# Hand-synchronised pool-mixer, DeepNorm and SwiGLU trunk with weight folding and split float32r matmuls

A Trainium2 kernel in raw Bass, reviewed for correctness before it was run.

## The reference

~~~python
import math
import jax, jax.numpy as jnp
from jax import lax
import numpy as np
D_MODEL = 1024
BATCH = 1
SEQ = 2048
DEPTH = 1
CHUNK = 64
N_META = 16
N_MIXERS = 3
POOL_WINDOWS = (2, 4, 8, 16)
N_POOL_GROUPS = len(POOL_WINDOWS)
POOL_GROUP = D_MODEL // N_POOL_GROUPS
N_HEADS = 8
HEAD_DIM = D_MODEL // N_HEADS
KV_LATENT = D_MODEL // 4
IDX_HEADS = 8
IDX_DIM = 64
TOPK_MAX = 256
Q_BLOCK = 128
CONV_WIDTH = 3
D_FF = -(-8 * D_MODEL // (3 * 256)) * 256
B_PROJ = D_MODEL + KV_LATENT + IDX_HEADS * IDX_DIM + IDX_DIM + IDX_HEADS
ALPHA = (2.0 * DEPTH) ** 0.25
BETA = (8.0 * DEPTH) ** -0.25
LN_EPS = 1e-5
kernel_name = "hybrid_pool_dsa_shortconv_deepnorm_trunk"
def _n_of_kind(kind):
    return (DEPTH - kind + N_MIXERS - 1) // N_MIXERS
def _chunk_ids(t):
    pos = jnp.arange(t)
    return jnp.where(pos < N_META, 0, 1 + (pos - N_META) // CHUNK)
def layer_norm(x, g, b):
    xf = x.astype(jnp.float32)
    mu = jnp.mean(xf, axis=-1, keepdims=True)
    var = jnp.mean(jnp.square(xf - mu), axis=-1, keepdims=True)
    y = (xf - mu) * lax.rsqrt(var + LN_EPS) * g.astype(jnp.float32) + b.astype(jnp.float32)
    return y.astype(x.dtype)
def swiglu_ffn(x, w_gu, w_down):
    gate, up = jnp.split(x @ w_gu, 2, axis=-1)
    return (jax.nn.silu(gate) * up) @ w_down
def pool_mixer(x, w_in, w_group, scale, w_out):
    b, t, _ = x.shape
    u = (x @ w_in).reshape(b, t, N_POOL_GROUPS, POOL_GROUP)
    cs = jnp.cumsum(u.astype(jnp.float32), axis=1)
    cs = jnp.pad(cs, ((0, 0), (1, 0), (0, 0), (0, 0)))
    hi = jnp.arange(t) + 1
    pooled = []
    for g, w in enumerate(POOL_WINDOWS):
        lo = jnp.maximum(hi - w, 0)
        win = cs[:, hi, g] - cs[:, lo, g]
        pooled.append(win / (hi - lo).astype(jnp.float32)[None, :, None])
    pooled = jnp.stack(pooled, axis=2).astype(x.dtype)
    y = jnp.einsum('btgc,gce->btge', pooled - u, w_group).reshape(b, t, D_MODEL)
    return (y * scale) @ w_out
def short_conv_mixer(x, w_in, conv_w, w_out):
    t = x.shape[1]
    bg, cg, hv = jnp.split(x @ w_in, 3, axis=-1)
    z = jnp.pad(cg * hv, ((0, 0), (CONV_WIDTH - 1, 0), (0, 0)))
    conv = sum(z[:, k:k + t] * conv_w[k] for k in range(CONV_WIDTH))
    return (bg * conv) @ w_out
def dsa_mixer(x, n_keys, w_in, w_uk, w_uv, w_out):
    b, t, _ = x.shape
    topk = min(TOPK_MAX, n_keys // 4)
    proj = x @ w_in
    o = 0
    q = proj[..., o:o + D_MODEL].reshape(b, t, N_HEADS, HEAD_DIM); o += D_MODEL
    c_kv = proj[..., o:o + KV_LATENT]; o += KV_LATENT
    q_idx = proj[..., o:o + IDX_HEADS * IDX_DIM].reshape(b, t, IDX_HEADS, IDX_DIM); o += IDX_HEADS * IDX_DIM
    k_idx = proj[..., o:o + IDX_DIM].astype(jnp.float32); o += IDX_DIM
    w_idx = proj[..., o:o + IDX_HEADS]
    nblk = -(-t // Q_BLOCK)
    tp = nblk * Q_BLOCK
    cid_all = _chunk_ids(tp)
    cid_k = cid_all[:t]
    def to_blocks(a):
        a = jnp.pad(a, [(0, 0), (0, tp - t)] + [(0, 0)] * (a.ndim - 2))
        return jnp.moveaxis(a.reshape(b, nblk, Q_BLOCK, *a.shape[2:]), 1, 0)
    def attend_block(args):
        qb, qib, wib, cq = args
        s = jnp.einsum('bqhd,bsd->bqhs', qib.astype(jnp.float32), k_idx)
        score = jnp.einsum('bqhs,bqh->bqs', jax.nn.relu(s), wib.astype(jnp.float32))
        allowed = cid_k[None, :] <= cq[:, None]
        score = jnp.where(allowed[None], score, -jnp.inf)
        top_val, top_idx = lax.top_k(score, topk)
        valid = top_val > -jnp.inf
        kv_sel = jax.vmap(lambda c, i: c[i])(c_kv, top_idx)
        q_lat = jnp.einsum('bqhd,hdl->bqhl', qb, w_uk)
        logits = jnp.einsum('bqhl,bqkl->bqhk', q_lat, kv_sel).astype(jnp.float32)
        logits = jnp.where(valid[:, :, None, :], logits * (HEAD_DIM ** -0.5), -jnp.inf)
        p = jax.nn.softmax(logits, axis=-1).astype(kv_sel.dtype)
        return jnp.einsum('bqhk,bqkl->bqhl', p, kv_sel)
    ctx = lax.map(attend_block, (to_blocks(q), to_blocks(q_idx), to_blocks(w_idx),
                                 cid_all.reshape(nblk, Q_BLOCK)))
    ctx = jnp.moveaxis(ctx, 0, 1).reshape(b, tp, N_HEADS, KV_LATENT)[:, :t]
    out = jnp.einsum('bthl,hld->bthd', ctx, w_uv).reshape(b, t, D_MODEL)
    return out @ w_out
def setup_inputs(seed: int = 0) -> dict:
    key = jax.random.key(seed)
    ks = iter(jax.random.split(key, 32))
    n_a, n_b, n_c = _n_of_kind(0), _n_of_kind(1), _n_of_kind(2)
    def nrm(shape, scale):
        return jax.random.normal(next(ks), shape, jnp.float32) * scale
    def near_one(shape):
        return 1.0 + nrm(shape, 0.02)
    d = D_MODEL
    return {
        "x": nrm((BATCH, SEQ, d), 1.0),
        "meta": nrm((N_META, d), 1.0),
        "a_w_in": nrm((n_a, d, d), d ** -0.5),
        "a_w_group": nrm((n_a, N_POOL_GROUPS, POOL_GROUP, POOL_GROUP), POOL_GROUP ** -0.5),
        "a_scale": near_one((n_a, d)),
        "a_w_out": nrm((n_a, d, d), BETA * d ** -0.5),
        "b_w_in": nrm((n_b, d, B_PROJ), d ** -0.5),
        "b_w_uk": nrm((n_b, N_HEADS, HEAD_DIM, KV_LATENT), HEAD_DIM ** -0.5),
        "b_w_uv": nrm((n_b, N_HEADS, KV_LATENT, HEAD_DIM), KV_LATENT ** -0.5),
        "b_w_out": nrm((n_b, d, d), BETA * d ** -0.5),
        "c_w_in": nrm((n_c, d, 3 * d), d ** -0.5),
        "c_conv": nrm((n_c, CONV_WIDTH, d), CONV_WIDTH ** -0.5),
        "c_w_out": nrm((n_c, d, d), BETA * d ** -0.5),
        "ln_mix_g": near_one((DEPTH, d)),
        "ln_mix_b": nrm((DEPTH, d), 0.02),
        "ffn_w_gu": nrm((DEPTH, d, 2 * D_FF), d ** -0.5),
        "ffn_w_down": nrm((DEPTH, D_FF, d), BETA * D_FF ** -0.5),
        "ln_ffn_g": near_one((DEPTH, d)),
        "ln_ffn_b": nrm((DEPTH, d), 0.02),
    }
def reference(x, meta, a_w_in, a_w_group, a_scale, a_w_out, b_w_in, b_w_uk, b_w_uv,
              b_w_out, c_w_in, c_conv, c_w_out, ln_mix_g, ln_mix_b, ffn_w_gu,
              ffn_w_down, ln_ffn_g, ln_ffn_b):
    b, seq, d = x.shape
    h = jnp.concatenate([jnp.broadcast_to(meta[None].astype(x.dtype), (b, N_META, d)), x], axis=1)
    for i in range(DEPTH):
        kind, j = i % N_MIXERS, i // N_MIXERS
        if kind == 0:
            m = pool_mixer(h, a_w_in[j], a_w_group[j], a_scale[j], a_w_out[j])
        elif kind == 1:
            m = dsa_mixer(h, seq, b_w_in[j], b_w_uk[j], b_w_uv[j], b_w_out[j])
        else:
            m = short_conv_mixer(h, c_w_in[j], c_conv[j], c_w_out[j])
        h = layer_norm(ALPHA * h + m, ln_mix_g[i], ln_mix_b[i])
        h = layer_norm(ALPHA * h + swiglu_ffn(h, ffn_w_gu[i], ffn_w_down[i]), ln_ffn_g[i], ln_ffn_b[i])
    return h[:, N_META:]
_drawn_inputs = setup_inputs
def setup_inputs(seed=0):
    import zlib
    import numpy as np
    out = dict(_drawn_inputs(seed))
    spreads = {}
    factors = {'meta': 8.0, 'a_scale': 6.832, 'ln_mix_b': 2.743, 'ln_ffn_g': 2.882, 'ln_ffn_b': 2.903}
    for name, (base, spread) in spreads.items():
        noise = np.random.default_rng([zlib.crc32(name.encode()), seed]).standard_normal(out[name].shape)
        drawn = base * np.exp(spread * noise) if base else spread * noise
        out[name] = __import__('jax').numpy.asarray(drawn.astype(out[name].dtype))
    for name, factor in factors.items():
        out[name] = (out[name] * factor).astype(out[name].dtype)
    return out
~~~

## The kernel

A first version; none has passed the check yet.

The kernel computes the depth-one trunk: pool mixer, layer norm, SwiGLU FFN, layer norm. It first folds `w_group`, `scale`, `1/w` and `w_out` into one matrix in `fold_dram`. It then streams 256-column weight chunks through two `raw`/`split` slots. Each fp32 operand is split into a float32r high and low part and multiplied in three passes, while transposes of the next token tile and of finished output tiles are slipped between matmuls. Five engines run their own loops over four 512-token blocks and are tied together only by counted semaphores.

~~~python
import math
from contextlib import ExitStack
import concourse.bass as bass
from concourse import mybir
F32 = mybir.dt.float32
F32R = mybir.dt.float32r
ALU = mybir.AluOpType
ACT = mybir.ActivationFunctionType
P = 128
TOK = 512
CW = 256
WINDOWS = (2, 4, 8, 16)
GROUPS = len(WINDOWS)
EPS = 1e-5
ALPHA = 2.0 ** 0.25
H = max(WINDOWS)
def trunk(nc, x, meta, w_in, w_group, scale, w_out, mix_g, mix_b, w_gu, w_down, ffn_g, ffn_b, out,
          fold_dram, h_dram):
    SEQ, D = x.shape
    N_META = meta.shape[0]
    FF = w_down.shape[0]
    KT = D // P
    FT = FF // P
    BLOCKS = SEQ // TOK
    TT = TOK // P
    PAIRS = D // CW
    JF = FF // CW
    DN = -(-FT // KT)
    KS = [min(KT, FT - KT * t) for t in range(DN)]
    assert KT == 8 and PAIRS == GROUPS == TT and N_META == H and D // GROUPS == CW
    MIX0 = GROUPS
    FFN0 = MIX0 + 2 * PAIRS * BLOCKS
    PER_FFN = 2 * JF + PAIRS * DN
    assert MIX0 % 2 == 0 and FFN0 % 2 == 0 and PER_FFN % 2 == 0
    def c_in(b, i):
        return b * (2 * PAIRS) + (MIX0 + i)
    def c_mix(b, i):
        return b * (2 * PAIRS) + (MIX0 + PAIRS + i)
    def c_gu(b, j, up):
        return b * PER_FFN + j * 2 + (FFN0 + up)
    def c_dn(b, p, t):
        return b * PER_FFN + (FFN0 + 2 * JF + DN * p + t)
    TURN0 = GROUPS + 2
    def turn_x(b):
        return b * (2 * TT) + TURN0
    x_rows = x.rearrange("(n p) d -> p n d", p=P)
    h_rows = h_dram.rearrange("(n p) d -> p n d", p=P)
    out_rows = out.rearrange("(n p) d -> p n d", p=P)
    win_v = w_in.rearrange("(k p) n -> p k n", p=P)
    wgu_v = w_gu.rearrange("(k p) n -> p k n", p=P)
    wdn_v = w_down.rearrange("(k p) n -> p k n", p=P)
    wout_v = w_out.rearrange("(k p) n -> p k n", p=P)
    fold_v = fold_dram.rearrange("(k p) n -> p k n", p=P)
    group_v = w_group.rearrange("g (t p) e -> p (g t) e", p=P)
    with ExitStack() as ctx:
        def sb(name, shape, dt=F32):
            return ctx.enter_context(nc.sbuf_tensor(name, shape, dt))
        def sem(name):
            return ctx.enter_context(nc.semaphore(name))
        act_base = -(-nc.sbuf_base // 32) * 32
        act_sb = sb("act_sb", [P, FT, 2, TOK], F32R)
        assert nc.sbuf_base == act_base + FT * 2 * TOK * 4
        spare = act_base + (KT + 2 * GROUPS) * 2 * TOK * 4
        sums = [nc.alloc_sbuf_tensor_at(f"sums{n}", [P, 2, H + TOK], F32, offset=spare + n * 2 * (H + TOK) * 4)
                for n in range(2)]
        fold_st = nc.alloc_sbuf_tensor_at("fold_st", [P, 2, 2, D], F32, offset=spare)
        assert spare + 4 * D * 4 <= act_base + FT * 2 * TOK * 4
        mov = sb("mov", [P, KT, 2, TOK], F32R)
        split = sb("split", [P, 2, 2, KT * CW], F32R)
        raw = sb("raw", [P, 2, KT * CW])
        z = sb("z", [P, TT, D])
        nat = sb("nat", [P, 2, D])
        gb = sb("gb", [P, 2, D])
        stage = sb("stage", [P, 2, H + TOK])
        hist = sb("hist", [P, KT, H])
        meta_t = sb("meta_t", [P, KT, 2, N_META], F32R)
        ident = sb("ident", [P, P])
        scale_sb = sb("scale_sb", [P, KT])
        stats = sb("stats", [P, TT, PAIRS, 6])
        mv = sb("mv", [P, TT, 2])
        var_eps = sb("var_eps", [P, TT])
        rstd = sb("rstd", [P, TT])
        minus_half = sb("minus_half", [P, TT])
        acc = ctx.enter_context(nc.psum_tensor("acc", [P, 4, TOK], F32))
        turn = ctx.enter_context(nc.psum_tensor("turn", [P, 2, TOK], F32))
        back = ctx.enter_context(nc.psum_tensor("back", [P, 2, TOK], F32))
        raw_landed = [sem("raw_landed0"), sem("raw_landed1")]
        nat_landed = [sem("nat_landed0"), sem("nat_landed1")]
        z_landed = sem("z_landed")
        group_landed = sem("group_landed")
        meta_landed = sem("meta_landed")
        scale_landed = sem("scale_landed")
        gb_landed = sem("gb_landed")
        fold_stored = [sem("fold_stored0"), sem("fold_stored1")]
        rows_stored = sem("rows_stored")
        ident_zero = sem("ident_zero")
        ident_ready = sem("ident_ready")
        half_ready = sem("half_ready")
        raw_scaled = sem("raw_scaled")
        w_hi_ready = sem("w_hi_ready")
        w_lo_ready = sem("w_lo_ready")
        chunk_done = sem("chunk_done")
        fold_a_staged = sem("fold_a_staged")
        fold_b_staged = sem("fold_b_staged")
        turn_done = sem("turn_done")
        turn_hi_ready = sem("turn_hi_ready")
        turn_lo_ready = sem("turn_lo_ready")
        meta_u_done = sem("meta_u_done")
        meta_u_taken = sem("meta_u_taken")
        u_staged = sem("u_staged")
        pool_link = sem("pool_link")
        d_ready = sem("d_ready")
        d_hi_ready = sem("d_hi_ready")
        d_lo_ready = sem("d_lo_ready")
        y_staged = sem("y_staged")
        back_done = sem("back_done")
        added = sem("added")
        silu_done = sem("silu_done")
        a_ready = sem("a_ready")
        a_hi_ready = sem("a_hi_ready")
        a_lo_ready = sem("a_lo_ready")
        stats_done = sem("stats_done")
        aggr_done = sem("aggr_done")
        var_ready = sem("var_ready")
        rstd_ready = sem("rstd_ready")
        centered = sem("centered")
        ln_applied = sem("ln_applied")
        block = ctx.enter_context(nc.Block())
        def pair(c2):
            return acc[:, 2 * c2:2 * c2 + 2, :]
        def staged():
            return stage[:, :, H:H + TOK]
        def f32(ap):
            return ap.bitcast(F32)
        @block.sync
        def _(sp):
            def load_chunk(c, slot, src, width=CW):
                if not (isinstance(c, int) and c < 2):
                    sp.wait_ge(w_lo_ready, c - 1)
                k = src.shape[1]
                dst = raw[:, slot, 0:k * width].rearrange("p (k n) -> p k n", n=width)
                sp.dma_start(dst, src).then_inc(raw_landed[slot], 16)
            def load_nat(rows, m, slot, tile):
                if not (isinstance(m, int) and m < 2):
                    sp.wait_ge(turn_done, m * 2 + (TURN0 - 2))
                sp.dma_start(nat[:, slot, :], rows[:, bass.ds(tile, 1), :].rearrange("p a d -> p (a d)")
                             ).then_inc(nat_landed[slot], 16)
            def load_z(rows, stage_no, b):
                if not (isinstance(stage_no, int) and stage_no == 0):
                    sp.wait_ge(rows_stored, stage_no * (16 * TT))
                sp.dma_start(z[:], rows[:, bass.ds(b * TT, TT), :]).then_inc(z_landed, 16)
            def store_rows(rows, stage_no, b, j):
                sp.wait_ge(ln_applied, stage_no * TT + (j + 1))
                sp.dma_start(rows[:, bass.ds(b * TT + j, 1), :].rearrange("p a d -> p (a d)"),
                             z[:, j, :]).then_inc(rows_stored, 16)
            def fold_chunk(g):
                load_chunk(g, g % 2, wout_v[:, 2 * g:2 * g + 2, :], D)
            def in_chunk(b, i):
                g = GROUPS - 1 - i
                load_chunk(c_in(b, i), i % 2, win_v[:, :, g * CW:(g + 1) * CW])
            def mix_chunk(b, i):
                load_chunk(c_mix(b, i), i % 2, fold_v[:, :, i * CW:(i + 1) * CW])
            def store_fold(g):
                sp.wait_ge(fold_a_staged, g + 1)
                sp.wait_ge(fold_b_staged, g + 1)
                row = 2 * (GROUPS - 1 - g)
                for t in range(2):
                    sp.dma_start(fold_v[:, row + t, :], fold_st[:, g % 2, t, :]).then_inc(fold_stored[g % 2], 16)
            sp.dma_start(z[:, 0:2, :].rearrange("p a (b e) -> p (a b) e", e=CW), group_v).then_inc(group_landed, 16)
            sp.dma_start(scale_sb[:], scale).then_inc(scale_landed, 16)
            fold_chunk(0)
            sp.dma_start(z[0:N_META, 2, :], meta).then_inc(meta_landed, 16)
            fold_chunk(1)
            load_nat(x_rows, 0, 0, 0)
            fold_chunk(2)
            load_nat(x_rows, 1, 1, 1)
            fold_chunk(3)
            load_nat(x_rows, 2, 0, 2)
            in_chunk(0, 0)
            store_fold(0)
            load_nat(x_rows, 3, 1, 3)
            in_chunk(0, 1)
            store_fold(1)
            for n, v in enumerate((mix_g, mix_b)):
                sp.dma_start(gb[:, n, :], v.partition_broadcast(P)).then_inc(gb_landed, 16)
            in_chunk(0, 2)
            store_fold(2)
            in_chunk(0, 3)
            store_fold(3)
            sp.wait_ge(turn_done, TURN0)
            load_z(x_rows, 0, 0)
            for n in range(2):
                sp.wait_ge(fold_stored[n], 16 * GROUPS)
            def next_nat(b, i, last):
                if last:
                    if i == 0:
                        sp.wait_ge(rows_stored, 16 * TT)
                    load_nat(h_rows, BLOCKS * TT + i, i % 2, i)
                else:
                    load_nat(x_rows, (b + 1) * TT + i, i % 2, (b + 1) * TT + i)
            def mixer_block(b, first=False, last=False):
                if not first:
                    for i in range(PAIRS):
                        in_chunk(b, i)
                    for j in range(1):
                        store_rows(h_rows, b - 1, b - 1, j)
                mix_chunk(b, 0)
                next_nat(b, 0, last)
                mix_chunk(b, 1)
                next_nat(b, 1, last)
                if not first:
                    store_rows(h_rows, b - 1, b - 1, 1)
                mix_chunk(b, 2)
                if not first:
                    store_rows(h_rows, b - 1, b - 1, 2)
                    store_rows(h_rows, b - 1, b - 1, 3)
                    load_z(x_rows, b, b)
                next_nat(b, 2, last)
                mix_chunk(b, 3)
                next_nat(b, 3, last)
            mixer_block(0, first=True)
            with sp.Fori(1, BLOCKS - 1) as b:
                mixer_block(b)
            mixer_block(BLOCKS - 1, last=True)
            def gu_chunks(b, j):
                for up in range(2):
                    load_chunk(c_gu(b, j, up), up, wgu_v[:, :, bass.ds(j * CW + up * FF, CW)])
            def ffn_block(b, first=False, last=False):
                rows, row_b = (h_rows, BLOCKS - 1) if first else (out_rows, b - 1)
                gu_chunks(b, 0)
                for j in range(1, 1 + TT):
                    gu_chunks(b, j)
                    store_rows(rows, b + (BLOCKS - 1), row_b, j - 1)
                if first:
                    for n, v in enumerate((ffn_g, ffn_b)):
                        sp.dma_start(gb[:, n, :], v.partition_broadcast(P)).then_inc(gb_landed, 16)
                load_z(h_rows, b + BLOCKS, b)
                with sp.Fori(1 + TT, JF) as j:
                    gu_chunks(b, j)
                for p in range(PAIRS):
                    for t in range(DN):
                        load_chunk(c_dn(b, p, t), (DN * p + t) % 2,
                                   wdn_v[:, KT * t:KT * t + KS[t], p * CW:(p + 1) * CW])
                        if t == 1 and not last:
                            load_nat(h_rows, (b + 1 + BLOCKS) * TT + p, p % 2, (b + 1) * TT + p)
            ffn_block(0, first=True)
            with sp.Fori(1, BLOCKS - 1) as b:
                ffn_block(b)
            ffn_block(BLOCKS - 1, last=True)
            for j in range(TT):
                store_rows(out_rows, 2 * BLOCKS - 1, BLOCKS - 1, j)
            sp.wait_ge(rows_stored, 2 * BLOCKS * TT * 16)
        @block.gpsimd
        def _(pool):
            nc.gpsimd.memset(ident[:], 0.0).then_inc(ident_zero, 1)
            pool.wait_ge(ident_zero, 1)
            nc.gpsimd.affine_select(out=ident[:], in_=ident[:], compare_op=ALU.not_equal, fill=1.0, base=0,
                                    pattern=[[-1, P]], channel_multiplier=1).then_inc(ident_ready, 1)
            nc.gpsimd.memset(minus_half[:], -0.5).then_inc(half_ready, 1)
            pool.wait_ge(half_ready, 1)
            with pool.Fori(0, 2 * BLOCKS) as s:
                pool.wait_ge(var_ready, s + 1)
                nc.gpsimd.tensor_tensor(rstd[:], var_eps[:], minus_half[:], ALU.pow).then_inc(rstd_ready, 1)
        @block.tensor
        def _(pe):
            def turn_unit(unit, bank, blocks, width):
                if not (isinstance(unit, int) and unit < 2):
                    pe.wait_ge(turn_lo_ready, unit - 1)
                for n, blk in enumerate(blocks):
                    rows = blk.shape[0]
                    mm = nc.tensor.transpose(turn[:, bank, n * width:(n + 1) * width], blk, ident[0:rows, 0:rows])
                mm.then_inc(turn_done, 1)
            def turn_tile(b, i):
                pe.wait_ge(nat_landed[i % 2], b * (16 * TT // 2) + 16 * (i // 2 + 1))
                for h in range(2):
                    turn_unit(turn_x(b) + (2 * i + h), h,
                              [nat[:, i % 2, k * P:(k + 1) * P] for k in range(4 * h, 4 * h + 4)], P)
            def turn_back(s, p):
                pe.wait_ge(y_staged, s * PAIRS + (p + 1))
                for m in range(2):
                    if not (isinstance(s, int) and s == 0 and p == 0):
                        pe.wait_ge(added, s * (2 * PAIRS) + (2 * p + m - 1))
                    for j in range(TT):
                        mm = nc.tensor.transpose(back[:, m, j * P:(j + 1) * P],
                                                 stage[:, m, H + j * P:H + (j + 1) * P], ident[:])
                    mm.then_inc(back_done, 1)
            def products(c, slot, banks, moving, kn, first=True, final=True, before=None, between=None):
                pe.wait_ge(w_lo_ready, c + 1)
                w = split[:, slot, :, 0:kn * CW].rearrange("p s (k n) -> p s k n", n=CW)
                for m in range(2):
                    dst = acc[:, 2 * banks + m, :]
                    for k in range(kn):
                        if before is not None and m == 0:
                            before(k)
                        w_hi = w[:, 0, k, m * P:(m + 1) * P]
                        w_lo = w[:, 1, k, m * P:(m + 1) * P]
                        v_hi, v_lo = moving(k)
                        nc.tensor.matmul(dst, w_hi, v_lo, start=first and k == 0, stop=False)
                        nc.tensor.matmul(dst, w_hi, v_hi, start=False, stop=False)
                        mm = nc.tensor.matmul(dst, w_lo, v_hi, start=False, stop=final and k == kn - 1)
                        if between is not None and m == 0 and k == min(3, kn - 1):
                            between()
                mm.then_inc(chunk_done, 1)
            def from_mov(k):
                return mov[:, k, 0, :], mov[:, k, 1, :]
            pe.wait_ge(ident_ready, 1)
            pe.wait_ge(group_landed, 16)
            group_sb = z[:, 0:2, :].rearrange("p a (b e) -> p (a b) e", e=CW)
            for g in range(GROUPS):
                turn_unit(g, g % 2, [group_sb[:, 2 * g + ct, et * P:(et + 1) * P] for et in range(2) for ct in range(2)], P)
            pe.wait_ge(meta_landed, 16)
            for h in range(2):
                turn_unit(GROUPS + h, h, [z[0:N_META, 2, k * P:(k + 1) * P] for k in range(4 * h, 4 * h + 4)], N_META)
            for g in range(GROUPS):
                pe.wait_ge(turn_lo_ready, g + 1)
                pe.wait_ge(w_lo_ready, g + 1)
                if g >= 1:
                    pe.wait_ge(fold_a_staged, g)
                    pe.wait_ge(fold_b_staged, g)
                w = split[:, g % 2].rearrange("p s (e n) -> p s e n", e=2)
                gt = act_sb[:, KT + g].rearrange("p s (e c) -> p s e c", e=2)
                for ct in range(2):
                    for n in range(2):
                        for et in range(2):
                            for n3, (a, b) in enumerate(((0, 1), (0, 0), (1, 0))):
                                mm = nc.tensor.matmul(acc[:, 2 * ct + n, :], gt[:, a, et, ct * P:(ct + 1) * P],
                                                      w[:, b, et, n * TOK:(n + 1) * TOK],
                                                      start=et == 0 and n3 == 0, stop=et == 1 and n3 == 2)
                mm.then_inc(chunk_done, 1)
                turn_tile(0, g)
            def meta_products(i):
                pe.wait_ge(w_lo_ready, c_in(0, i) + 1)
                if i >= 2:
                    pe.wait_ge(meta_u_taken, i - 1)
                w = split[:, i % 2].rearrange("p s (k n) -> p s k n", n=CW)
                for m in range(2):
                    for k in range(KT):
                        for n3, (a, b) in enumerate(((0, 1), (0, 0), (1, 0))):
                            mm = nc.tensor.matmul(back[:, i % 2, m * H:(m + 1) * H], w[:, a, k, m * P:(m + 1) * P],
                                                  meta_t[:, k, b, :], start=k == 0 and n3 == 0,
                                                  stop=k == KT - 1 and n3 == 2)
                mm.then_inc(meta_u_done, 1)
            def mixer_block(b, first=False):
                pe.wait_ge(turn_lo_ready, turn_x(b) + 2 * TT)
                for i in range(PAIRS):
                    if first:
                        meta_products(i)
                    if i >= 2:
                        pe.wait_ge(u_staged, b * PAIRS + (i - 1))
                    elif first:
                        pe.wait_ge([fold_a_staged, fold_b_staged][i], GROUPS)
                    else:
                        pe.wait_ge(y_staged, b * PAIRS - 1 + i)
                    products(c_in(b, i), i % 2, i % 2, from_mov, KT,
                             between=(lambda: turn_back(b - 1, PAIRS - 1)) if i == 0 and not first else None)
                if first:
                    pe.wait_ge(meta_u_taken, PAIRS)
                for i in range(PAIRS):
                    if i < 2:
                        pe.wait_ge(u_staged, b * PAIRS + (PAIRS - 1 + i))
                    else:
                        pe.wait_ge(y_staged, b * PAIRS + (i - 1))
                    def d_is_ready(k):
                        if i == 0 and k % 2 == 0:
                            pe.wait_ge(d_lo_ready, b * PAIRS + (k // 2 + 1))
                    def others():
                        if i >= 1:
                            turn_back(b, i - 1)
                        turn_tile(b + 1, i)
                    products(c_mix(b, i), i % 2, i % 2, lambda k: (act_sb[:, k, 0, :], act_sb[:, k, 1, :]), KT,
                             before=d_is_ready, between=others)
            mixer_block(0, first=True)
            with pe.Fori(1, BLOCKS) as b:
                mixer_block(b)
            def ffn_block(b, last=False):
                s = b + BLOCKS
                pe.wait_ge(turn_lo_ready, turn_x(s) + 2 * TT)
                for up in range(2):
                    pe.wait_ge(y_staged, s * PAIRS - 1 + up)
                    products(c_gu(b, 0, up), up, up, from_mov, KT,
                             between=(lambda: turn_back(s - 1, PAIRS - 1)) if up == 0 else None)
                with pe.Fori(1, JF) as j:
                    pe.wait_ge(silu_done, b * JF + j)
                    products(c_gu(b, j, 0), 0, 0, from_mov, KT)
                    pe.wait_ge(a_ready, b * JF + j)
                    products(c_gu(b, j, 1), 1, 1, from_mov, KT)
                for p in range(PAIRS):
                    if p >= 2:
                        pe.wait_ge(y_staged, s * PAIRS + (p - 1))
                    else:
                        pe.wait_ge([silu_done, a_ready][p], b * JF + JF)
                    for t in range(DN):
                        def a_is_split(k):
                            if p == 0 and k % 2 == 0:
                                pe.wait_ge(a_lo_ready, b * JF + ((KT * t + k) // 2 + 1))
                        def others():
                            if t == 0 and p >= 1:
                                turn_back(s, p - 1)
                            if t == 1 and not last:
                                turn_tile(s + 1, p)
                        products(c_dn(b, p, t), (DN * p + t) % 2, p % 2,
                                 lambda k: (act_sb[:, KT * t + k, 0, :], act_sb[:, KT * t + k, 1, :]), KS[t],
                                 first=t == 0, final=t == DN - 1, before=a_is_split, between=others)
            with pe.Fori(0, BLOCKS - 1) as b:
                ffn_block(b)
            ffn_block(BLOCKS - 1, last=True)
            turn_back(2 * BLOCKS - 1, PAIRS - 1)
        @block.scalar
        def _(act):
            def split_hi(c, slot, kn=KT):
                if isinstance(c, int):
                    act.wait_ge(raw_landed[slot], 16 * (c // 2 + 1))
                else:
                    act.wait_ge(raw_landed[slot], (c - slot) * 8 + 16)
                if not (isinstance(c, int) and c < 2):
                    act.wait_ge(chunk_done, c - 1)
                nc.scalar.copy(split[:, slot, 0, 0:kn * CW], raw[:, slot, 0:kn * CW]).then_inc(w_hi_ready, 1)
            def turn_hi(unit, bank, dst, width=P):
                act.wait_ge(turn_done, unit + 1)
                src = turn[:, bank, 0:4 * width].rearrange("p (k n) -> p k n", k=4)
                nc.scalar.copy(dst, src).then_inc(turn_hi_ready, 1)
            def turn_tile_hi(b, i):
                for h in range(2):
                    turn_hi(turn_x(b) + (2 * i + h), h, mov[:, 4 * h:4 * h + 4, 0, i * P:(i + 1) * P])
            def stage_u(b, i):
                act.wait_ge(chunk_done, c_in(b, i) + 1)
                nc.scalar.copy(staged(), pair(i % 2)).then_inc(u_staged, 1)
            def stage_y(s, p, c):
                act.wait_ge(chunk_done, c + 1)
                nc.scalar.copy(staged(), pair(p % 2)).then_inc(y_staged, 1)
            def d_hi(b, i):
                act.wait_ge(d_ready, b * PAIRS + (i + 1))
                nc.scalar.copy(act_sb[:, 2 * i:2 * i + 2, 0, :], sums[1][:, :, H:]).then_inc(d_hi_ready, 1)
            for g in range(GROUPS):
                turn_hi(g, g % 2, act_sb[:, KT + g, 0, :].rearrange("p (k n) -> p k n", k=4))
            for h in range(2):
                turn_hi(GROUPS + h, h, meta_t[:, 4 * h:4 * h + 4, 0, :], N_META)
            for g in range(GROUPS):
                act.wait_ge(raw_scaled, 2 * g + 2)
                if g >= 1:
                    def stage_fold(gp):
                        act.wait_ge(chunk_done, gp + 1)
                        if gp >= 2:
                            act.wait_ge(fold_stored[gp % 2], 32)
                        nc.scalar.copy(fold_st[:, gp % 2, 0, :].rearrange("p (a n) -> p a n", a=2),
                                       pair(0)).then_inc(fold_a_staged, 1)
                if g >= 2:
                    stage_fold(g - 2)
                split_hi(g, g % 2)
                if g >= 2:
                    turn_tile_hi(0, g - 2)
            stage_fold(GROUPS - 2)
            split_hi(c_in(0, 0), 0)
            turn_tile_hi(0, GROUPS - 2)
            stage_fold(GROUPS - 1)
            turn_tile_hi(0, GROUPS - 1)
            split_hi(c_in(0, 1), 1)
            def mixer_block(b, first=False):
                for i in range(PAIRS):
                    if i == 0 and not first:
                        stage_y(b - 1, PAIRS - 1, c_mix(b - 1, PAIRS - 1))
                    if i >= 1:
                        if i == 1 and not first:
                            act.wait_ge(back_done, b * (2 * PAIRS))
                        stage_u(b, i - 1)
                    if not (first and i == 0):
                        split_hi(c_in(b, i + 1), (i + 1) % 2)
                    if i >= 1:
                        d_hi(b, i - 1)
                for i in range(PAIRS):
                    if i == 0:
                        stage_u(b, PAIRS - 1)
                        d_hi(b, PAIRS - 1)
                    else:
                        if i >= 2:
                            act.wait_ge(back_done, b * (2 * PAIRS) + 2 * (i - 1))
                        stage_y(b, i - 1, c_mix(b, i - 1))
                    split_hi(c_mix(b, i + 1), (i + 1) % 2)
                    turn_tile_hi(b + 1, i)
            mixer_block(0, first=True)
            with act.Fori(1, BLOCKS) as b:
                mixer_block(b)
            def silu(b, j):
                act.wait_ge(chunk_done, c_gu(b, j, 0) + 1)
                if not (isinstance(j, int) and j == 0):
                    act.wait_ge(a_lo_ready, b * JF + j)
                nc.scalar.activation(staged(), pair(0), ACT.Silu).then_inc(silu_done, 1)
            def a_hi(b, j):
                act.wait_ge(a_ready, b * JF + j + 1)
                nc.scalar.copy(act_sb[:, bass.ds(j * 2, 2), 0, :], staged()).then_inc(a_hi_ready, 1)
            def ffn_block(b, last=False):
                s = b + BLOCKS
                act.wait_ge(back_done, s * (2 * PAIRS) - 2)
                stage_y(s - 1, PAIRS - 1, c_gu(b, 0, 0) - 1)
                split_hi(c_gu(b, 0, 1), 1)
                act.wait_ge(back_done, s * (2 * PAIRS))
                silu(b, 0)
                split_hi(c_gu(b, 1, 0), 0)
                with act.Fori(1, JF) as j:
                    split_hi(c_gu(b, j, 1), 1)
                    a_hi(b, j - 1)
                    silu(b, j)
                    split_hi(c_gu(b, j + 1, 0), 0)
                for p in range(PAIRS):
                    for t in range(DN):
                        if t == 0 and p == 0:
                            a_hi(b, JF - 1)
                        if t == 0 and p >= 1:
                            if p == 1:
                                act.wait_ge(a_lo_ready, b * JF + JF)
                            else:
                                act.wait_ge(back_done, s * (2 * PAIRS) + 2 * (p - 1))
                            stage_y(s, p - 1, c_dn(b, p - 1, DN - 1))
                        n = DN * p + t + 1
                        if n < DN * PAIRS:
                            split_hi(c_dn(b, 0, n), n % 2, KS[n % DN])
                        elif not last:
                            split_hi(c_gu(b + 1, 0, 0), 0)
                        if t == 1 and not last:
                            turn_tile_hi(s + 1, p)
            with act.Fori(0, BLOCKS - 1) as b:
                ffn_block(b)
            ffn_block(BLOCKS - 1, last=True)
            act.wait_ge(back_done, 2 * BLOCKS * 2 * PAIRS - 2)
            stage_y(2 * BLOCKS - 1, PAIRS - 1, c_dn(BLOCKS - 1, PAIRS - 1, DN - 1))
        @block.vector
        def _(dve):
            def split_lo(c, slot, kn=KT):
                dve.wait_ge(w_hi_ready, c + 1)
                nc.vector.tensor_tensor(split[:, slot, 1, 0:kn * CW], raw[:, slot, 0:kn * CW],
                                        f32(split[:, slot, 0, 0:kn * CW]), ALU.subtract).then_inc(w_lo_ready, 1)
            def turn_lo(unit, bank, dst, hi, width=P):
                dve.wait_ge(turn_hi_ready, unit + 1)
                src = turn[:, bank, 0:4 * width].rearrange("p (k n) -> p k n", k=4)
                nc.vector.tensor_tensor(dst, src, f32(hi), ALU.subtract).then_inc(turn_lo_ready, 1)
            def turn_tile_lo(b, i):
                for h in range(2):
                    cols = slice(i * P, (i + 1) * P)
                    turn_lo(turn_x(b) + (2 * i + h), h, mov[:, 4 * h:4 * h + 4, 1, cols], mov[:, 4 * h:4 * h + 4, 0, cols])
            LINKS = [1 + int(math.log2(w)) if w > 2 else 1 for w in reversed(WINDOWS)]
            LINKS_BLOCK = sum(LINKS)
            def pool(b, i):
                w = WINDOWS[GROUPS - 1 - i]
                link = [b * LINKS_BLOCK + sum(LINKS[:i])]
                def linked(ins):
                    ins.then_inc(pool_link, 1)
                    link[0] = link[0] + 1
                    dve.wait_ge(pool_link, link[0])
                dve.wait_ge(u_staged, b * PAIRS + (i + 1))
                linked(nc.vector.tensor_copy(stage[:, :, 0:H], hist[:, 2 * i:2 * i + 2, :]))
                nc.vector.tensor_copy(hist[:, 2 * i:2 * i + 2, :], stage[:, :, TOK:TOK + H])
                if w == 2:
                    nc.vector.tensor_tensor(sums[1][:, :, H:], stage[:, :, H - 1:H + TOK - 1], stage[:, :, H:],
                                            ALU.subtract).then_inc(d_ready, 1)
                    return
                levels = int(math.log2(w))
                cur = stage
                for n in range(levels):
                    shift = 2 ** n
                    lo = H - (w - 2 * shift)
                    nxt = sums[(levels - 1 - n) % 2]
                    linked(nc.vector.tensor_tensor(nxt[:, :, lo:], cur[:, :, lo:],
                                                   cur[:, :, lo - shift:H + TOK - shift], ALU.add))
                    cur = nxt
                nc.vector.scalar_tensor_tensor(out=sums[1][:, :, H:], in0=stage[:, :, H:], scalar=-float(w),
                                               in1=cur[:, :, H:], op0=ALU.mult, op1=ALU.add).then_inc(d_ready, 1)
            def d_lo(b, i):
                dve.wait_ge(d_hi_ready, b * PAIRS + (i + 1))
                nc.vector.tensor_tensor(act_sb[:, 2 * i:2 * i + 2, 1, :], sums[1][:, :, H:],
                                        f32(act_sb[:, 2 * i:2 * i + 2, 0, :]), ALU.subtract).then_inc(d_lo_ready, 1)
            def add_rows(s, p):
                if p == 0:
                    dve.wait_ge(z_landed, s * 16 + 16)
                for m in range(2):
                    dve.wait_ge(back_done, s * (2 * PAIRS) + (2 * p + m + 1))
                    cols = z[:, :, p * CW + m * P:p * CW + (m + 1) * P]
                    nc.vector.scalar_tensor_tensor(out=cols, in0=cols, scalar=ALPHA,
                                                   in1=back[:, m, :].rearrange("p (j n) -> p j n", j=TT),
                                                   op0=ALU.mult, op1=ALU.add).then_inc(added, 1)
                dve.wait_ge(added, s * (2 * PAIRS) + (2 * p + 2))
                for j in range(TT):
                    nc.vector.bn_stats(stats[:, j, p, :], z[:, j, p * CW:(p + 1) * CW]).then_inc(stats_done, 1)
            def stats_are_done(s):
                dve.wait_ge(stats_done, s * (PAIRS * TT) + PAIRS * TT)
            def aggregate(s):
                for j in range(TT):
                    nc.vector.bn_aggr(mv[:, j, :], stats[:, j].rearrange("p a b -> p (a b)")).then_inc(aggr_done, 1)
                dve.wait_ge(aggr_done, s * TT + TT)
                nc.vector.tensor_scalar(var_eps[:], mv[:, :, 1], EPS, None, ALU.add).then_inc(var_ready, 1)
            def apply(s, j):
                if j == 0:
                    dve.wait_ge(rstd_ready, s + 1)
                nc.vector.scalar_tensor_tensor(out=z[:, j, :], in0=z[:, j, :], scalar=mv[:, j, 0:1], in1=gb[:, 0, :],
                                               op0=ALU.subtract, op1=ALU.mult).then_inc(centered, 1)
                dve.wait_ge(centered, s * TT + (j + 1))
                nc.vector.scalar_tensor_tensor(out=z[:, j, :], in0=z[:, j, :], scalar=rstd[:, j:j + 1], in1=gb[:, 1, :],
                                               op0=ALU.mult, op1=ALU.add).then_inc(ln_applied, 1)
            def scale_raw(g):
                dve.wait_ge(raw_landed[g % 2], 16 * (g // 2 + 1))
                for e in range(2):
                    half = raw[:, g % 2, e * D:(e + 1) * D]
                    nc.vector.tensor_scalar(half, half, scale_sb[:, 2 * g + e:2 * g + e + 1], 1.0 / WINDOWS[g],
                                            ALU.mult, ALU.mult).then_inc(raw_scaled, 1)
            def stage_fold(g):
                dve.wait_ge(chunk_done, g + 1)
                if g >= 2:
                    dve.wait_ge(fold_stored[g % 2], 32)
                nc.vector.tensor_copy(fold_st[:, g % 2, 1, :].rearrange("p (a n) -> p a n", a=2),
                                      pair(1)).then_inc(fold_b_staged, 1)
            dve.wait_ge(scale_landed, 16)
            for g in range(GROUPS):
                t = act_sb[:, KT + g]
                turn_lo(g, g % 2, t[:, 1, :].rearrange("p (k n) -> p k n", k=4), t[:, 0, :].rearrange("p (k n) -> p k n", k=4))
            for h in range(2):
                turn_lo(GROUPS + h, h, meta_t[:, 4 * h:4 * h + 4, 1, :], meta_t[:, 4 * h:4 * h + 4, 0, :], N_META)
            for g in range(GROUPS):
                scale_raw(g)
                if g >= 2:
                    stage_fold(g - 2)
                split_lo(g, g % 2)
                if g >= 2:
                    turn_tile_lo(0, g - 2)
            stage_fold(GROUPS - 2)
            split_lo(c_in(0, 0), 0)
            turn_tile_lo(0, GROUPS - 2)
            stage_fold(GROUPS - 1)
            turn_tile_lo(0, GROUPS - 1)
            split_lo(c_in(0, 1), 1)
            dve.wait_ge(gb_landed, 32)
            def take_meta(i):
                dve.wait_ge(meta_u_done, i + 1)
                nc.vector.tensor_copy(hist[:, 2 * i:2 * i + 2, :],
                                      back[:, i % 2, 0:2 * H].rearrange("p (m n) -> p m n", m=2)).then_inc(meta_u_taken, 1)
            def mixer_block(b, first=False):
                for i in range(PAIRS):
                    if first:
                        take_meta(i)
                        if i >= 1:
                            dve.wait_ge(meta_u_taken, i)
                    if i == 0 and not first:
                        add_rows(b - 1, PAIRS - 1)
                        stats_are_done(b - 1)
                    if first and i == 1:
                        for n in range(2):
                            dve.wait_ge(fold_stored[n], 16 * GROUPS)
                    if i >= 1:
                        pool(b, i - 1)
                    if not (first and i == 0):
                        split_lo(c_in(b, i + 1), (i + 1) % 2)
                    if i == 0 and not first:
                        aggregate(b - 1)
                    if i >= 1:
                        d_lo(b, i - 1)
                    if not first:
                        for j in ((0,), (), (1,), (2, 3))[i]:
                            apply(b - 1, j)
                for i in range(PAIRS):
                    if i == 0:
                        if first:
                            dve.wait_ge(meta_u_taken, PAIRS)
                        pool(b, PAIRS - 1)
                        d_lo(b, PAIRS - 1)
                    split_lo(c_mix(b, i + 1), (i + 1) % 2)
                    if i >= 1:
                        add_rows(b, i - 1)
                    turn_tile_lo(b + 1, i)
            mixer_block(0, first=True)
            with dve.Fori(1, BLOCKS) as b:
                mixer_block(b)
            def gated(b, j):
                dve.wait_ge(chunk_done, c_gu(b, j, 1) + 1)
                dve.wait_ge(silu_done, b * JF + j + 1)
                nc.vector.tensor_tensor(staged(), staged(), pair(1), ALU.mult).then_inc(a_ready, 1)
            def a_lo(b, j):
                dve.wait_ge(a_hi_ready, b * JF + j + 1)
                nc.vector.tensor_tensor(act_sb[:, bass.ds(j * 2, 2), 1, :], staged(),
                                        f32(act_sb[:, bass.ds(j * 2, 2), 0, :]), ALU.subtract).then_inc(a_lo_ready, 1)
            def ffn_block(b, last=False):
                s = b + BLOCKS
                add_rows(s - 1, PAIRS - 1)
                stats_are_done(s - 1)
                split_lo(c_gu(b, 0, 1), 1)
                aggregate(s - 1)
                apply(s - 1, 0)
                split_lo(c_gu(b, 1, 0), 0)
                def gate_up(j, tile=None):
                    gated(b, j - 1)
                    split_lo(c_gu(b, j, 1), 1)
                    a_lo(b, j - 1)
                    if tile is not None:
                        apply(s - 1, tile)
                    split_lo(c_gu(b, j + 1, 0), 0)
                for j in range(1, TT):
                    gate_up(j, j)
                dve.wait_ge(gb_landed, 64)
                with dve.Fori(TT, JF) as j:
                    gate_up(j)
                for p in range(PAIRS):
                    for t in range(DN):
                        n = DN * p + t + 1
                        if p == 0 and t == 0:
                            gated(b, JF - 1)
                        if n < DN * PAIRS:
                            split_lo(c_dn(b, 0, n), n % 2, KS[n % DN])
                        elif not last:
                            split_lo(c_gu(b + 1, 0, 0), 0)
                        if t == 0 and p == 0:
                            a_lo(b, JF - 1)
                        if t == 0 and p >= 1:
                            add_rows(s, p - 1)
                        if t == 1 and not last:
                            turn_tile_lo(s + 1, p)
            with dve.Fori(0, BLOCKS - 1) as b:
                ffn_block(b)
            ffn_block(BLOCKS - 1, last=True)
            add_rows(2 * BLOCKS - 1, PAIRS - 1)
            stats_are_done(2 * BLOCKS - 1)
            aggregate(2 * BLOCKS - 1)
            for j in range(TT):
                apply(2 * BLOCKS - 1, j)
def kernel(**inputs):
    import numpy as np
    import concourse.bacc as bacc
    from concourse import mybir as mb
    from concourse.bass_utils import run_bass_kernel_spmd
    seq, d = inputs["x"].shape[1:]
    names = ["x", "meta", "a_w_in", "a_w_group", "a_scale", "a_w_out", "ln_mix_g", "ln_mix_b",
             "ffn_w_gu", "ffn_w_down", "ln_ffn_g", "ln_ffn_b"]
    arrays = {}
    for name in names:
        a = np.asarray(inputs[name])
        arrays[name] = np.ascontiguousarray(a if name == "meta" else a[0])
    arrays["a_scale"] = np.ascontiguousarray(arrays["a_scale"].reshape(-1, P).T)
    nc = bacc.Bacc("TRN2", target_bir_lowering=False, num_devices=1)
    args = [nc.dram_tensor(n, arrays[n].shape, mb.dt.from_np(arrays[n].dtype), kind="ExternalInput").ap() for n in names]
    args.append(nc.dram_tensor("out", (seq, d), mb.dt.float32, kind="ExternalOutput").ap())
    args.append(nc.dram_tensor("fold_dram", (d, d), mb.dt.float32, kind="Internal").ap())
    args.append(nc.dram_tensor("h_dram", (seq, d), mb.dt.float32, kind="Internal").ap())
    trunk(nc, *args)
    r = run_bass_kernel_spmd(nc, [arrays], core_ids=[0])
    return r.results[0]["out"].reshape(1, seq, d)
~~~

## The check

The check is the build for the chip, then a run in the instruction-level simulator with its race detector on. The run must end, and the outputs must be finite and agree with the reference within bounds. The ways it can end:

A. it passes
B. a data race: two accesses to the same memory (SBUF, PSUM or DRAM) that nothing orders, a PSUM bank conflict among them
C. a semaphore race: a wait that different increments can meet, or an increment or clear that is not ordered with a wait and can change what the wait sees
D. deadlock or hang: instructions wait on each other for ever, whether the build finds the cycle, the simulator stops, or the run times out
E. NaN or inf turns up in an output or on the way
F. wrong values: finite, but they differ from the reference by more than the check allows
G. a read of memory that was never written or still holds another tile's data, or an access out of bounds
H. the build refuses the kernel: no space, an operand or instruction that the hardware rules do not allow, or a check of the builder such as low-precision accumulation
I. the chip stops the program with an error

## The review, before the run

Sizes: KT=8, FT=22, BLOCKS=TT=PAIRS=4, JF=11, DN=3, KS=[8,8,6]. Chunks are numbered 0–3 for the fold, 8b+4+i and 8b+8+i for the mixer, and 34b+36.. for the FFN. The numbers run on without gaps: `c_mix(3,4)`=36=`c_gu(0,0,0)`, `c_gu(b,11,0)`=`c_dn(b,0,0)`, `c_dn(b,0,12)`=`c_gu(b+1,0,0)`. Slot always equals chunk parity.

**Shared `stage` buffer (least trust).** It carries u, y and the gated activations.
- `stage_u` follows `d_hi`, whose `d_ready` wait covers every pool read, the `hist` copy included.
- `silu` waits for `a_lo_ready`.
- `stage_y(s,1)` and `stage_y(s,2)` wait for `back_done`.
- In `mixer_block`, `stage_y(b - 1, PAIRS - 1, ...)` has no `back_done` wait, although the FFN and the tail have one. It waits for `chunk_done` of `c_mix(b-1,3)`. `turn_back(b-1,2)` is issued inside that chunk, before its last matmul. The Trainium skill, "TensorE: Matmul & The Clock Gate", says matmuls complete in program order, so the read has ended. Every `mm.then_inc` here leans on the same rule.

**Weight slots.** `load_chunk` waits `w_lo_ready >= c-1`, so both readers of chunk c-2 are done. `split_hi` waits `chunk_done >= c-1`. `split_lo` follows `w_hi_ready`. Safe.

**PSUM.**
- acc: the four cases (`u_staged`, `y_staged`, `silu_done`/`a_ready`, `fold_*_staged`) each name the last reader of that bank pair. For example, `y_staged >= 4b-1` is `stage_y(b-1,2)` on pair 0.
- turn: unit n waits for `turn_lo` of n-2, and DVE reads only after ACT.
- back: bank m waits for `added` of the previous pair. Meta use is closed by `meta_u_taken >= 4`.
- Groups open at once lie in different banks; the two meta groups in one bank run one after the other.

**mov and act_sb.** `turn_tile_hi(b+1,0)` follows `stage_u(b,3)`, which waits for the last in-chunk. In the FFN it follows `a_hi(b,10)`, and `a_ready` implies the last up chunk is done. `d_hi` and `a_hi` follow the previous block's last chunk through `stage_y`.

**Aliases.** `sums` (8448 B) and `fold_st` (16384 B) lie in the last 24576 B of `act_sb`. The first pool waits `fold_stored >= 64` on both semaphores, and each receives four stores of 16.

**z, gb and DRAM.** `load_z` waits for 64 per stage, which is every store issued so far. The mixer's `rows_stored` wait of 64 is already implied by the earlier wait of 128. The second `gb` load follows all four `ln_applied` of stage 3, and DVE waits for 64 before using it.

**DVE on itself.** Pool links count 5+4+3+1=13 per block, matching `LINKS`. `added`, `stats_done`, `aggr_done` and `centered` cover the read-after-write cases in `add_rows`, `aggregate` and `apply`.

**Deadlock.** The prologue was walked step by step. `stage_fold(2)` needs `store_fold(0)`, which follows `in_chunk(0,0)` (`w_lo >= 3`) and tile 2 (`turn_done >= 8`); both come earlier. In the mixer, `load_z` precedes `add_rows(b,0)`. In the FFN, `store_rows(j-1)` needs an `apply` placed before any split whose load is still unissued. No cycle found.

**Indices and values.** Level starts 2, 4, 8, 16 for w=16 read only written columns. `hist` is filled from the 16 meta rows, so every x token has a full window. The reversed group order matches in `win_v`, `hist`, `act_sb` and the `fold_v` rows. For w=2, u[t-1]-u[t] is right. Three float32r passes drop only low times low.

**Build.** SBUF sums to about 211.6 KB. The Trainium skill, "SBUF — State Buffer", gives about 208 KiB (212992 B) usable, so roughly 1.3 KB remains. The other open points are the GpSimd `ALU.pow`, the flattened `bn_aggr` input and `alloc_sbuf_tensor_at`. No line shown contradicts them.

A 64%, B 9%, C 3%, D 5%, E 1%, F 4%, G 2%, H 11%, I 1%.
Forecast: A.

## The result

The version passed the check.

## Why

The one run shown is the pass. The explanation below is read from the code, and every "would have" in it is not run.

**`stage`.** One buffer carries u, y and the gated activations. After the first slice of a block, `stage_u` can overwrite it because ACT has run the previous slice's `d_hi`, which waits `d_ready`; that increment sits on the last DVE read in `pool`. The first `stage_u` of a later block follows a `back_done` wait instead. For j > 0, `silu` waits `act.wait_ge(a_lo_ready, b * JF + j)`; for j = 0 a `back_done` wait stands before it. Without that wait, ACT could overwrite `stage` while `a_lo` still subtracted from it (not run).

The mixer's `stage_y(b - 1, PAIRS - 1, c_mix(b - 1, PAIRS - 1))` has no `back_done` wait. It needs none, because `turn_back(b-1,2)` is issued through `between` at `m == 0`, ahead of the last matmul of that chunk. `chunk_done` is raised by that last matmul, and matmuls complete in order. Had `others` run after `products`, `chunk_done` would no longer have covered the transposes' reads (not run).

**Weight slots.** Chunk numbers never skip: `c_mix(0,4)` and `c_in(1,0)` are both 12, `c_mix(3,4)` and `c_gu(0,0,0)` both 36, and `PER_FFN` is 2·11+4·3=34. All of 4, 36 and 34 are even, so slot equals parity; the assert on `MIX0`, `FFN0` and `PER_FFN` guards it. `sp.wait_ge(w_lo_ready, c - 1)` means chunk c-2 has been read by both ACT and DVE. A wait of c-2 would have let the DMA land under `split_lo` (not run).

**PSUM.** `acc`, `turn` and `back` take 4+2+2 banks, all eight. A `turn` bank is reused after `turn_lo_ready >= unit - 1`, and DVE itself reads after ACT. A `back` bank is reused after `added` reaches the count of the previous use of that bank. The meta products use `back` first, and `pe.wait_ge(meta_u_taken, PAIRS)` closes that use. Down-projection groups stay open over three chunks in their own banks, while the transposes go to other banks.

**Overlaid memory.** `sums` and `fold_st` share bytes in the top six tiles of `act_sb`. DVE waits for 64 on both `fold_stored` semaphores before the first `pool`; each receives two groups of two stores of 16. A wait of 32 would have allowed `sums` to overwrite rows still being stored (not run).

**Pool values.** For w=16 the levels start at columns 2, 4, 8 and 16 and read back 1, 2, 4 and 8, so no level reads a column that the one before left unwritten. Links are 5+4+3+1=13 per block, as `LINKS` says. `hist` is filled from the 16 meta rows, so `1.0 / WINDOWS[g]` in the fold is right for every output row.

**Progress.** In the mixer SP issues `load_z` before `mix_chunk(b, 3)`. The four `apply` calls that its stores need come in the first DVE loop, before any split of that chunk. In the FFN, `apply(s - 1, j)` precedes `split_lo(c_gu(b, j + 1, 0), 0)`, while SP has already issued chunk j before it waits for that store.

The pass does not show how close any pair came to colliding, nor how far the outputs lie from the bounds. It does not say which waits are redundant.

## On a chip

The simulator pass leaves open how closely the chip's float32r products, its GpSimd `ALU.pow` and its `Silu` match what the check accepted; nothing shown measures these. The Trainium skill, "ScalarE: Activation LUTs", says that activation results come from tables with per-function error budgets, so `Silu` accuracy deserves its own measurement.

## The review in hindsight

The forecast was right. The step that decided it was the `stage` paragraph: it noticed that the mixer's `stage_y` lacks the `back_done` wait its FFN twin has, and closed the suspicion by placing `turn_back(b-1,2)` inside the chunk, before the matmul that raises `chunk_done`. Counting chunk numbers across the phase borders and the two `fold_stored` totals of 64 closed the next two risks.

There is a real gap in coverage, though it cost nothing. The review does not check the reuse of the `nat` slots (their wait appears only in its deadlock walk), nor `var_eps` and `rstd`, which carry values to GpSimd and back. The lines close both. `load_nat` waits `m * 2 + (TURN0 - 2)`, which is 2m+4, the count when both units of tile m-2 are done. All four `apply` calls of a stage come before the next `aggregate` on DVE, so `var_ready` cannot release a new `rstd` while the old one is needed.

The 11% on a refusal by the builder was fair given what was printed: the tiles sum to 211,568 bytes, and nothing in the code settles `ALU.pow` or the room left.

## What to carry to other kernels

When one of two twin code paths lacks a wait, look for the increment that already covers the access before calling it a race: here a semaphore on the last matmul covers every transpose issued before it on the same engine. In kernels with counted semaphores, check the numbering at each phase border and the parity of each phase's length, since slots and waits both hang on them. For overlaid buffers, add up every store that must land and compare the total with the wait.
